# A change to a kernel

A Trainium2 kernel in Tile for eight cores. Each change is traced through the code before it is run; then its result is given, and at the end why.

## The reference

~~~python
import jax, jax.numpy as jnp
from jax import lax
import numpy as np
D_MODEL = 2048
BATCH = 1
SEQ = 512
DEPTH = 1
CHUNK = 64
D_MIX = D_MODEL
SB_HEADS = 8
SB_HEAD_DIM = 128
SB_WIDTH = SB_HEADS * SB_HEAD_DIM
SB_BLOCK = 128
SG_GROUPS = 8
SG_WIDTH = D_MIX - SB_WIDTH
SG_GROUP_DIM = SG_WIDTH // SG_GROUPS
SG_BLOCK = 128
IN_WIDTH = 3 * SB_WIDTH + 2 * SG_WIDTH
PEER_HEADS = 8
PEER_N_KEYS = 128
PEER_N_EXPERTS = PEER_N_KEYS * PEER_N_KEYS
PEER_KEY_DIM = 128
PEER_TOPK = 16
PEER_TOKEN_BLOCK = 128
RMS_EPS = 1e-6
kernel_name = 'hybrid_stickbreak_gmlp_peer'
def rms_norm(x, gain=None):
    xf = x.astype(jnp.float32)
    y = xf * lax.rsqrt(jnp.mean(xf * xf, axis=-1, keepdims=True) + RMS_EPS)
    if gain is not None:
        y = y * gain.astype(jnp.float32)
    return y.astype(x.dtype)
def stick_breaking_attention(q, k, v):
    b, s, h, d = q.shape
    scale = d ** -0.5
    outs = []
    for i in range(s // SB_BLOCK):
        start, end = i * SB_BLOCK, (i + 1) * SB_BLOCK
        z = jnp.einsum('bqhd,bkhd->bhqk', q[:, start:end], k[:, :end]).astype(jnp.float32) * scale
        t_pos = start + jnp.arange(SB_BLOCK)[:, None]
        s_pos = jnp.arange(end)[None, :]
        strict = s_pos < t_pos
        log_rem = jnp.where(strict, jax.nn.log_sigmoid(-z), 0.0)
        tail = lax.cumsum(log_rem, axis=3, reverse=True) - log_rem
        w = jnp.where(strict, jnp.exp(jax.nn.log_sigmoid(z) + tail), 0.0)
        outs.append(jnp.einsum('bhqk,bkhd->bqhd', w.astype(v.dtype), v[:, :end]))
    return jnp.concatenate(outs, axis=1)
def chunked_spatial_gating(u, v, w_s, b_s, g_v):
    b, s, g, c = u.shape
    n = s // SG_BLOCK
    chunk_id = jnp.arange(SG_BLOCK) // CHUNK
    mask = chunk_id[:, None] >= chunk_id[None, :]
    w = jnp.where(mask[None], w_s, 0.0).astype(v.dtype)
    vb = rms_norm(v, g_v).reshape(b, n, SG_BLOCK, g, c)
    mixed = jnp.einsum('gpq,bnqgc->bnpgc', w, vb) + b_s.T[None, None, :, :, None].astype(v.dtype)
    return u * mixed.reshape(b, s, g, c)
def peer_ffn(h, w_query, sub_keys, expert_u, expert_v):
    b, s, d = h.shape
    t = b * s
    hf = h.reshape(t, d)
    q = rms_norm((hf @ w_query).reshape(t, PEER_HEADS, 2 * PEER_KEY_DIM))
    q = q.reshape(t, PEER_HEADS, 2, PEER_KEY_DIM)
    s1 = jnp.einsum('thk,nk->thn', q[:, :, 0], sub_keys[0]).astype(jnp.float32)
    s2 = jnp.einsum('thk,nk->thn', q[:, :, 1], sub_keys[1]).astype(jnp.float32)
    v1, i1 = lax.top_k(s1, PEER_TOPK)
    v2, i2 = lax.top_k(s2, PEER_TOPK)
    n_cand = PEER_TOPK * PEER_TOPK
    cand_score = (v1[..., :, None] + v2[..., None, :]).reshape(t, PEER_HEADS, n_cand)
    cand_idx = (i1[..., :, None] * PEER_N_KEYS + i2[..., None, :]).reshape(t, PEER_HEADS, n_cand)
    top_score, top_pos = lax.top_k(cand_score, PEER_TOPK)
    expert_idx = jnp.take_along_axis(cand_idx, top_pos, axis=-1)
    gate = jax.nn.softmax(top_score, axis=-1)
    nb = t // PEER_TOKEN_BLOCK
    k_tot = PEER_HEADS * PEER_TOPK
    def block(args):
        hb, idx, gb = args
        u_sel = jnp.take(expert_u, idx, axis=0)
        act = jax.nn.gelu(jnp.einsum('tkd,td->tk', u_sel, hb).astype(jnp.float32), approximate=False) * gb
        v_sel = jnp.take(expert_v, idx, axis=0)
        return jnp.einsum('tk,tkd->td', act.astype(hb.dtype), v_sel)
    out = lax.map(block, (hf.reshape(nb, PEER_TOKEN_BLOCK, d),
                          expert_idx.reshape(nb, PEER_TOKEN_BLOCK, k_tot),
                          gate.reshape(nb, PEER_TOKEN_BLOCK, k_tot)))
    return out.reshape(b, s, d)
def setup_float32(seed: int = 0) -> dict:
    key = jax.random.key(0)
    ks = jax.random.split(key, 16)
    f32 = jnp.float32
    nrm = lambda k, shape, scale: jax.random.normal(k, shape, f32) * scale
    gain = lambda k, shape: 1.0 + 0.02 * jax.random.normal(k, shape, f32)
    return {
        'x': jax.random.normal(ks[0], (BATCH, SEQ, D_MODEL), f32),
        'norm_mix': gain(ks[1], (DEPTH, D_MODEL)),
        'w_in': nrm(ks[2], (DEPTH, D_MODEL, IN_WIDTH), D_MODEL ** -0.5),
        'q_norm': gain(ks[3], (DEPTH, SB_HEAD_DIM)),
        'k_norm': gain(ks[4], (DEPTH, SB_HEAD_DIM)),
        'sg_norm': gain(ks[5], (DEPTH, SG_GROUPS, SG_GROUP_DIM)),
        'sg_w': nrm(ks[6], (DEPTH, SG_GROUPS, SG_BLOCK, SG_BLOCK), SG_BLOCK ** -0.5),
        'sg_b': 1.0 + 0.1 * jax.random.normal(ks[7], (DEPTH, SG_GROUPS, SG_BLOCK), f32),
        'out_norm_sb': gain(ks[8], (DEPTH, SB_WIDTH)),
        'out_norm_sg': gain(ks[9], (DEPTH, SG_WIDTH)),
        'w_out': nrm(ks[10], (DEPTH, D_MIX, D_MODEL), D_MIX ** -0.5),
        'norm_ffn': gain(ks[11], (DEPTH, D_MODEL)),
        'peer_w_query': nrm(ks[12], (DEPTH, D_MODEL, PEER_HEADS * 2 * PEER_KEY_DIM), D_MODEL ** -0.5),
        'peer_sub_keys': nrm(ks[13], (DEPTH, 2, PEER_N_KEYS, PEER_KEY_DIM), PEER_KEY_DIM ** -0.5),
        'peer_u': nrm(ks[14], (DEPTH, PEER_N_EXPERTS, D_MODEL), D_MODEL ** -0.5),
        'peer_v': nrm(ks[15], (DEPTH, PEER_N_EXPERTS, D_MODEL), PEER_HEADS ** -0.5),
    }
def reference_float32(x, norm_mix, w_in, q_norm, k_norm, sg_norm, sg_w, sg_b, out_norm_sb, out_norm_sg,
              w_out, norm_ffn, peer_w_query, peer_sub_keys, peer_u, peer_v):
    b, s, _ = x.shape
    for layer in range(DEPTH):
        h = rms_norm(x, norm_mix[layer])
        proj = h @ w_in[layer]
        q, k, v, u_g, v_g = jnp.split(
            proj, [SB_WIDTH, 2 * SB_WIDTH, 3 * SB_WIDTH, 3 * SB_WIDTH + SG_WIDTH], axis=-1)
        q = rms_norm(q.reshape(b, s, SB_HEADS, SB_HEAD_DIM), q_norm[layer])
        k = rms_norm(k.reshape(b, s, SB_HEADS, SB_HEAD_DIM), k_norm[layer])
        v = v.reshape(b, s, SB_HEADS, SB_HEAD_DIM)
        y_sb = stick_breaking_attention(q, k, v).reshape(b, s, SB_WIDTH)
        u_g = jax.nn.gelu(u_g, approximate=False).reshape(b, s, SG_GROUPS, SG_GROUP_DIM)
        v_g = jax.nn.gelu(v_g, approximate=False).reshape(b, s, SG_GROUPS, SG_GROUP_DIM)
        y_sg = chunked_spatial_gating(u_g, v_g, sg_w[layer], sg_b[layer], sg_norm[layer]).reshape(b, s, SG_WIDTH)
        y = jnp.concatenate([rms_norm(y_sb, out_norm_sb[layer]), rms_norm(y_sg, out_norm_sg[layer])], axis=-1)
        x = x + y @ w_out[layer]
        h2 = rms_norm(x, norm_ffn[layer])
        x = x + peer_ffn(h2, peer_w_query[layer], peer_sub_keys[layer], peer_u[layer], peer_v[layer])
    return x
_drawn_inputs = setup_float32
def setup_float32(seed=0):
    import zlib
    import numpy as np
    out = dict(_drawn_inputs(seed))
    spreads = {}
    factors = {'q_norm': 5.451,
     'k_norm': 5.368,
     'sg_norm': 4.2,
     'out_norm_sb': 3.449,
     'out_norm_sg': 3.451,
     'norm_ffn': 3.034}
    for name, (base, spread) in spreads.items():
        noise = np.random.default_rng([zlib.crc32(name.encode()), seed]).standard_normal(out[name].shape)
        drawn = base * np.exp(spread * noise) if base else spread * noise
        out[name] = __import__('jax').numpy.asarray(drawn.astype(out[name].dtype))
    for name, factor in factors.items():
        out[name] = (out[name] * factor).astype(out[name].dtype)
    return out
def setup_inputs():
    return {k: jnp.asarray(v).astype(jnp.bfloat16) for k, v in setup_float32(0).items()}
def reference(**inputs):
    out = reference_float32(**{k: v.astype(jnp.float32) for k, v in inputs.items()})
    return jax.tree.map(lambda v: v.astype(jnp.bfloat16), out)
~~~

## The kernel

This version passes the check below. Parts that the changes do not touch are left out, as marked.

~~~python
from contextlib import ExitStack
import concourse.bass as bass
from concourse import mybir
from concourse.masks import make_identity
BF = mybir.dt.bfloat16
F32 = mybir.dt.float32
U32 = mybir.dt.uint32
AF = mybir.ActivationFunctionType
ALU = mybir.AluOpType
AX = mybir.AxisListType
GROUPS = [list(range(8))]
# ... lines 12 to 18 stand in the diff
        "w_out": (None, None, s),
        "peer_w_query": (None, None, s),
        "peer_u": (None, s, None),
        "peer_v": (None, s, None),
# ... lines 23 to 29 left out
def kernel(tc, ins, outs):
    nc = tc.nc
    out = outs[0]
    with ExitStack() as es:
        const = es.enter_context(tc.sbuf_pool(name="const", bufs=1))
        uvp = es.enter_context(tc.sbuf_pool(name="uvp", bufs=17))
        usp = es.enter_context(tc.sbuf_pool(name="usp", bufs=3))
        ph = es.enter_context(tc.sbuf_pool(name="ph", bufs=1))
        small = es.enter_context(tc.sbuf_pool(name="small", bufs=1))
# ... lines 39 to 44 stand in the diff
            return pst.tile([128, 1024], BF, name=name, tag="tp")
        def tpf(name):
            return pst.tile([128, 512], F32, name=name, tag="tp")
        def utp(name):
            return psu.tile([128, 1024], BF, name=name, tag="utp")
        def sm(shape, name, dt=F32):
            return small.tile(shape, dt, name=name, tag=name)
        pid = nc.sync.partition_id()
        xt = []
        for t in range(4):
# ... lines 55 to 62 stand in the diff
            w_c = ph.tile([128, 4, 640], BF, name=f"win{c}", offset=40 * KB + c * 5 * KB)
            win.append(w_c)
        def load_w(cols):
            for c in range(4):
                for s in cols:
# ... lines 68 to 80 stand in the diff
        nc.sync.dma_start(out=sgb[:], in_=ins["sg_b"][0, :, :])
        sgw = const.tile([128, 128], BF, name="sgw")
        nc.sync.dma_start(out=sgw[:], in_=ins["sg_w"][0, 0, :, :])
        skey = const.tile([128, 2, 128], BF, name="skey")
# ... lines 85 to 90 stand in the diff
        omask = const.tile([128, 8], F32, name="omask")
        nc.sync.dma_start(out=omask[:], in_=zsel[:, bass.ds(pid, 8)])
        ident = const.tile([128, 128], BF, name="ident")
        make_identity(nc, ident[:])
        identf = const.tile([128, 128], F32, name="identf")
        make_identity(nc, identf[:])
        ones = const.tile([128, 128], BF, name="ones")
# ... lines 98 to 106 stand in the diff
        nc.gpsimd.affine_select(out=strict[:], in_=onesf[:], pattern=[[1, 128]], compare_op=ALU.is_gt,
                                fill=0.0, base=0, channel_multiplier=-1)
        zeros = const.tile([128, 128], BF, name="zeros")
        nc.gpsimd.memset(zeros[:], 0.0)
        maskneg = const.tile([128, 128], BF, name="maskneg")
        nc.gpsimd.affine_select(out=maskneg[:], in_=zeros[:], pattern=[[1, 128]], compare_op=ALU.is_gt,
                                fill=-30000.0, base=0, channel_multiplier=-1)
# ... lines 114 to 122 left out
        def rstd_act(dst, src, scale):
            nc.scalar.activation(dst, src, AF.Ln, scale=scale, bias=eps[:, 0:1])
            nc.scalar.activation(dst, dst, AF.Exp, scale=-0.5)
        def hilo(pay, src, o=512, n=4):
            nc.vector.tensor_copy(pay[:, o:o + n], src)
            nc.vector.tensor_tensor(out=pay[:, o + n:o + 2 * n], in0=src, in1=pay[:, o:o + n], op=ALU.subtract)
# ... lines 129 to 139 stand in the diff
                for h in range(2):
                    for k in range(4):
                        kt = k4 * 4 + k
                        nc.tensor.transpose(tp[:, k * 256 + h * 128:k * 256 + h * 128 + 128],
                                            xt[2 * pr + h][:, kt * 128:(kt + 1) * 128], ident[:])
# ... lines 145 to 164 stand in the diff
            p = tpf(name + "P")
            for t in range(n):
                dg = pool(f"{name}dg{t}")
# ... lines 168 to 256 stand in the diff
            def send_y(src, gain, name, off):
                pay = att.tile([128, 520], BF, name=name + "pay")
                sq = att.tile([128, 512], BF, name=name + "ysq")
                nc.scalar.activation(sq[:], src, AF.Square)
                nc.vector.tensor_scalar(out=pay[:, 0:512], in0=src, scalar1=gain, scalar2=None, op0=ALU.mult)
                sp = tpf(name + "ss")
                for t in range(4):
                    nc.tensor.matmul(sp[:, t:t + 1], sq[:, t * 128:(t + 1) * 128], ones[:, 0:1], start=True, stop=True)
                hilo(pay, sp[:, 0:4])
                allv = ph.tile([128, 8, 520], BF, name=name + "all", offset=off)
                with tc.collective(replica_groups=GROUPS, shared_outs=[allv[:]], sems=1) as cc:
                    inc = cc.remote_dma_broadcast_einops(allv[:], pay[:], remote_sem=cc.sems[0],
# ... lines 269 to 305 stand in the diff
            nc.sync.dma_start(out=wq[:], in_=ins["peer_w_query"][0].rearrange("(k p) c -> p k c", p=128))
            def ystat(allv, name):
                rs = sm([128, 4], name)
# ... lines 309 to 314 left out
            for t in range(4):
                p = big(f"xP{t}")
                xP.append(p)
                for r in range(8):
                    nc.tensor.matmul(p[:, 0:256], ysg_all[:, r, t * 128:(t + 1) * 128], wo[:, 8 + r, :],
# ... lines 320 to 325 stand in the diff
            h2 = []
            for hf in range(2):
                h2p = tpb(f"h2p{hf}")
                for i in range(2):
                    t = 2 * hf + i
# ... lines 331 to 347 left out
                hilo(pay, ss2[:, 2 * hf:2 * hf + 2], 512, 2)
                h = ph.tile([128, 8, 516], BF, name=f"h2{hf}", offset=hf * 8256)
                with tc.collective(replica_groups=GROUPS, shared_outs=[h[:]], sems=1) as cc:
                    inc = cc.remote_dma_broadcast_einops(h[:], pay[:], remote_sem=cc.sems[0],
# ... lines 352 to 357 stand in the diff
            qa = [big("qa0"), big("qa1")]
            rs2 = sm([128, 4], "rs2")
            for hf in range(2):
                hs = slice(2 * hf, 2 * hf + 2)
                sumhilo(rs2[:, hs], h2[hf], 512, 2)
                rstd_act(rs2[:, hs], rs2[:, hs], 1.0 / 2048)
                rb = gb.tile([128, 256], BF, name=f"rb{hf}")
                bcast_rows(rb[:], rs2[:, hs], 2,
                           lambda nm: gb.tile([128, 128], F32, name=nm, tag="dg2", bufs=2), f"rb{hf}")
                for m in range(2):
# ... lines 368 to 373 stand in the diff
                                            in1=rb[:].unsqueeze(1).to_broadcast([128, 2, 256]), op=ALU.mult)
            qs = [None, None]
            qsq = [None, None]
            for m in range(2):
                qs[m] = ph.tile([128, 512], F32, name=f"qs{m}", offset=56 * KB + m * 2 * KB)
                qsq[m] = ph.tile([128, 512], BF, name=f"qsq{m}", offset=21 * KB + m * KB)
                if m == 0:
                    nc.vector.tensor_copy(qs[m][:], qa[m][:])
# ... lines 382 to 387 stand in the diff
                    nc.tensor.matmul(sP[m][:, t * 128:(t + 1) * 128], qs[m][:, t * 128:(t + 1) * 128], skT[:, m, :],
                                     start=True, stop=True)
            ssqP = tpf("ssqP")
# ... lines 391 to 394 left out
            ssq = sm([128, 4], "ssq")
            nc.scalar.copy(ssq[:], ssqP[:, 0:4])
            sc = sm([128, 4], "sc")
            nc.vector.tensor_tensor(out=sc[:], in0=rs2[:], in1=rs2[:], op=ALU.mult)
# ... lines 399 to 404 stand in the diff
                for t in range(4):
                    s_in = sP[m][:, t * 128:(t + 1) * 128]
                    wk = gb.tile([128, 128], F32, name="wk", bufs=2)
# ... lines 408 to 455 left out
            src = gb.tile([16, 8, 3, 64], BF, name="src")
            for q0, qn_ in ((0, 2), (2, 1)):
                tr = tpb(f"tr{q0}")
                for q in range(q0, q0 + qn_):
                    for t in range(4):
                        o = (q - q0) * 512 + t * 128
                        nc.tensor.transpose(tr[0:16, o:o + 128], trip[:, q, t * 16:(t + 1) * 16], ident[:])
# ... lines 463 to 468 stand in the diff
                                                     src[:].rearrange("p s q t -> p s (q t)"),
                                                     remote_sem=cc.sems[0], rearrange="R k S t -> S (R k) t")
                cc.wait_inc(cc.sems[0], inc, acquire=[rec[:]])
            gs = ph.tile([128, 128, 64], BF, name="gs", offset=40 * KB)
            for c in range(4):
# ... lines 474 to 476 left out
                nc.vector.tensor_tensor(out=oh2[:], in0=iota[:],
                                        in1=rec[:, 1, tsl].unsqueeze(1).to_broadcast([128, 128, 16]), op=ALU.is_equal)
                nc.vector.tensor_tensor(out=oh1[:], in0=iota[:],
# ... lines 480 to 487 stand in the diff
                    t0 = c * 16 + b * 4
                    dst = gs[:, :, t0:t0 + 4].rearrange("p i t -> p t i")
                    srcv = gp4[:].rearrange("p (t i) -> p t i", t=4)
# ... lines 491 to 494 left out
            grec = ph.tile([128, 8, 16, 64], BF, name="grec", offset=0)
            with tc.collective(replica_groups=GROUPS, shared_outs=[grec[:]], sems=1) as cc:
                inc = cc.remote_dma_broadcast_einops(
                    grec[:].rearrange("p r g t -> p r (g t)"),
# ... lines 499 to 535 stand in the diff
                    nd = d1 - d0
                    base = (t % 2) * 4 * KB + pi * 3 * KB
                    part = ph.tile([128, 8, nd, 64], BF, name=f"part{t}{pi}", offset=base)
                    for d in range(d0, d1):
# ... lines 540 to 543 left out
                        for i in range(2):
                            nc.vector.scalar_tensor_tensor(
                                out=part[:, 4 * i:4 * i + 4, d - d0, :],
                                in0=x1[:, t, :].rearrange("p (s f) -> p s f", s=4),
# ... lines 548 to 567 stand in the diff
~~~

## The check

Each version is built for the chip and then run in the instruction-level simulator with its race detector on. The run must end, and the outputs must be finite and agree with the reference within bounds. A version can fail by a data race, a semaphore race, a deadlock, NaN or inf, wrong values, a read of memory that it has not written, or a refusal by the build. The simulator fills memory that was never written with NaN and refuses most reads of bytes that still belong to an earlier tile. Tile gives a tile its slot at its first write; tiles of one tag take their slots in the order in which the code first writes them, while other ready work may be reordered; a deadlock over slots is found when the kernel is built.

## Change 1, to the kernel above

~~~diff
--- before.py
+++ after.py
@@ -12,7 +12,7 @@
 EPS = 1e-6
 NEG = -3.0e38
 KB = 1024
-AOFF = [0, 2048, 3584, 4608]
+ET = mybir.EngineType
 def input_shard_spec():
     s = ("core_a", "core_b", "hbm")
     return {
@@ -39,6 +39,7 @@
         psb = es.enter_context(tc.psum_pool(name="psb", bufs=5))
         pst = es.enter_context(tc.psum_pool(name="pst", bufs=1))
         psu = es.enter_context(tc.psum_pool(name="psu", bufs=2))
+        es.enter_context(tc.manual_schedule(engines={ET.PE, ET.DVE, ET.Activation}))
         def big(name):
             return psb.tile([128, 512], F32, name=name, tag="big")
         def tpb(name):
@@ -55,8 +56,10 @@
             x_t = ph.tile([128, 2048], BF, name=f"x{t}", offset=t * 4 * KB)
             nc.sync.dma_start(out=x_t[:], in_=ins["x"][0, t * 128:(t + 1) * 128, :])
             xt.append(x_t)
-        prow = const.tile([21, 128], BF, name="prow")
-        nc.scalar.dma_start(out=prow[0:16, :], in_=ins["norm_mix"].rearrange("o (k p) -> (o k) p", p=128))
+        prow = const.tile([16, 128], BF, name="prow")
+        prowq = const.tile([2, 128], BF, name="prowq")
+        prows = const.tile([3, 128], BF, name="prows")
+        nc.scalar.dma_start(out=prow[:], in_=ins["norm_mix"].rearrange("o (k p) -> (o k) p", p=128))
         win = []
         wn = ins["w_in"]
         for c in range(4):
@@ -68,13 +71,13 @@
                     src = wn[0, c * 512:(c + 1) * 512, bass.ds(pid * 128 + s * 1024, 128)]
                     nc.sync.dma_start(out=win[c][:, :, s * 128:(s + 1) * 128],
                                       in_=src.rearrange("(k p) c -> p k c", p=128))
-        load_w((3, 4))
-        nc.sync.dma_start(out=prow[16:17, :], in_=ins["q_norm"][:, :])
-        nc.sync.dma_start(out=prow[17:18, :], in_=ins["k_norm"][:, :])
-        nc.sync.dma_start(out=prow[18:19, :], in_=ins["sg_norm"][0, :, :])
-        nc.sync.dma_start(out=prow[19:20, :], in_=ins["out_norm_sb"][:, :])
-        nc.sync.dma_start(out=prow[20:21, :], in_=ins["out_norm_sg"][:, :])
-        load_w((0, 1, 2))
+        load_w((0,))
+        nc.sync.dma_start(out=prowq[0:1, :], in_=ins["q_norm"][:, :])
+        nc.sync.dma_start(out=prowq[1:2, :], in_=ins["k_norm"][:, :])
+        load_w((1, 4, 3, 2))
+        nc.sync.dma_start(out=prows[0:1, :], in_=ins["sg_norm"][0, :, :])
+        nc.sync.dma_start(out=prows[1:2, :], in_=ins["out_norm_sb"][:, :])
+        nc.sync.dma_start(out=prows[2:3, :], in_=ins["out_norm_sg"][:, :])
         nfrow = const.tile([1, 256], BF, name="nfrow")
         nc.sync.dma_start(out=nfrow[:], in_=ins["norm_ffn"][:, :])
         sgb = const.tile([1, 128], BF, name="sgb")
@@ -85,6 +88,10 @@
         nc.sync.dma_start(out=skey[:], in_=ins["peer_sub_keys"][0].rearrange("s n k -> n s k"))
         x_own = const.tile([128, 4, 256], BF, name="x_own")
         nc.sync.dma_start(out=x_own[:], in_=ins["x"][0, :, bass.ds(pid * 256, 256)].rearrange("(t p) c -> p t c", p=128))
+        def load_u(g):
+            us = usp.tile([128, 2048], BF, name="us", tag="us")
+            nc.sync.dma_start(out=us[:], in_=ins["peer_u"][0, g * 128:(g + 1) * 128, :])
+            return us
         zsel = const.tile([128, 15], F32, name="zsel")
         nc.vector.memset(zsel[:], 0.0)
         nc.vector.memset(zsel[:, 7:8], 1.0)
@@ -98,9 +105,9 @@
         nc.gpsimd.memset(ones[:], 1.0)
         onesf = const.tile([128, 128], F32, name="onesf")
         nc.gpsimd.memset(onesf[:], 1.0)
-        negones = const.tile([128, 128], F32, name="negones")
+        negones = const.tile([128, 128], BF, name="negones")
         nc.gpsimd.memset(negones[:], -1.0)
-        negtri = const.tile([128, 128], F32, name="negtri")
+        negtri = const.tile([128, 128], BF, name="negtri")
         nc.gpsimd.affine_select(out=negtri[:], in_=negones[:], pattern=[[-1, 128]], compare_op=ALU.is_ge,
                                 fill=0.0, base=0, channel_multiplier=1)
         strict = const.tile([128, 128], F32, name="strict")
@@ -129,11 +136,21 @@
         def sumhilo(dst, allv, o=512, n=4):
             v = allv[:, :, o:o + 2 * n].rearrange("p r (h t) -> p t h r", h=2)
             nc.vector.tensor_reduce(out=dst, in_=v, axis=AX.XY, op=ALU.add)
-        gp = utp("gp")
+        gp = tpb("gp")
         nc.tensor.transpose(gp[:, 0:16], prow[0:16, :], ident[0:16, 0:16])
         gmix = const.tile([128, 16], F32, name="gmix")
         nc.vector.tensor_copy(gmix[:], gp[:, 0:16])
+        ssx = sm([128, 8], "ssx")
+        rsx = sm([128, 4], "rsx")
+        junk = ph.tile([128, 1024], BF, name="junk", offset=20 * KB)
+        junk2 = ph.tile([128, 1024], BF, name="junk2", offset=22 * KB)
+        def xsq(t):
+            nc.scalar.activation(junk[:], xt[t][:, 0:1024], AF.Square, accum_out=ssx[:, t:t + 1])
+            nc.vector.scalar_tensor_tensor(out=junk2[:], in0=xt[t][:, 1024:2048], scalar=1.0,
+                                           in1=xt[t][:, 1024:2048], op0=ALU.mult, op1=ALU.mult,
+                                           accum_out=ssx[:, 4 + t:5 + t])
         hT = ph.tile([128, 16, 512], BF, name="hT", offset=24 * KB)
+        xsq(0)
         for pr in range(2):
             for k4 in range(4):
                 tp = utp(f"xT{pr}{k4}")
@@ -145,20 +162,15 @@
                 for k in range(4):
                     kt = k4 * 4 + k
                     dst = hT[:, kt, pr * 256:(pr + 1) * 256]
-                    if (k4 * 4 + k) % 5 < 3:
+                    if k % 2 == 0:
                         nc.vector.tensor_scalar(out=dst, in0=tp[:, k * 256:(k + 1) * 256],
                                                 scalar1=gmix[:, kt:kt + 1], scalar2=None, op0=ALU.mult)
                     else:
                         nc.scalar.activation(dst, tp[:, k * 256:(k + 1) * 256], AF.Copy, scale=gmix[:, kt:kt + 1])
-        ssx = sm([128, 8], "ssx")
-        rsx = sm([128, 4], "rsx")
-        junk = ph.tile([128, 1024], BF, name="junk", offset=20 * KB)
-        junk2 = ph.tile([128, 1024], BF, name="junk2", offset=22 * KB)
-        for t in range(4):
-            nc.scalar.activation(junk[:], xt[t][:, 0:1024], AF.Square, accum_out=ssx[:, t:t + 1])
-            nc.vector.scalar_tensor_tensor(out=junk2[:], in0=xt[t][:, 1024:2048], scalar=1.0,
-                                           in1=xt[t][:, 1024:2048], op0=ALU.mult, op1=ALU.mult,
-                                           accum_out=ssx[:, 4 + t:5 + t])
+            if pr == 0:
+                xsq(1)
+        xsq(2)
+        xsq(3)
         nc.vector.tensor_tensor(out=rsx[:], in0=ssx[:, 0:4], in1=ssx[:, 4:8], op=ALU.add)
         rstd_act(rsx[:], rsx[:], 1.0 / 2048)
         def bcast_rows(dst, col, n, pool, name):
@@ -168,89 +180,168 @@
                 nc.vector.tensor_scalar(out=dg[:], in0=identf[:], scalar1=col[:, t:t + 1], scalar2=None, op0=ALU.mult)
                 nc.tensor.matmul(p[:, t * 128:(t + 1) * 128], onesf[:], dg[:], start=True, stop=True)
             nc.vector.tensor_copy(dst, p[:, 0:n * 128])
-        gp2 = tpb("gp2")
-        nc.tensor.transpose(gp2[:, 0:21], prow[0:21, :], ident[0:21, 0:21])
-        gains = const.tile([128, 21], F32, name="gains")
-        nc.vector.tensor_copy(gains[:], gp2[:, 0:21])
-        gq = const.tile([128, 1], F32, name="gq")
-        nc.vector.tensor_scalar(out=gq[:], in0=gains[:, 16:17], scalar1=128.0 ** -0.5, scalar2=None, op0=ALU.mult)
-        wTp = tpb("wTp")
-        nc.tensor.transpose(wTp[:, 0:128], sgw[:], ident[:])
-        nc.tensor.transpose(wTp[:, 128:256], skey[:, 0, :], ident[:])
-        nc.tensor.transpose(wTp[:, 256:384], skey[:, 1, :], ident[:])
-        sgwT = const.tile([128, 128], BF, name="sgwT")
-        nc.vector.tensor_copy(sgwT[:], wTp[:, 0:128])
-        nc.vector.memset(sgwT[64:128, 0:64], 0.0)
-        skT = const.tile([128, 2, 128], F32, name="skT")
-        nc.vector.tensor_copy(skT[:].rearrange("p s n -> p (s n)"), wTp[:, 128:384])
-        bBp = tpf("bBp")
-        nc.tensor.matmul(bBp[:, 0:128], ones[0:1, :], sgb[0:1, :], start=True, stop=True)
-        nc.tensor.matmul(bBp[:, 128:384], ones[0:1, :], nfrow[0:1, :], start=True, stop=True)
-        bB = const.tile([128, 384], F32, name="bB")
-        nc.vector.tensor_copy(bB[:], bBp[:, 0:384])
+        ut = []
+        ust = [load_u(g) for g in range(16)]
+        fills = [0, None]
+        def fill(n):
+            for _ in range(n):
+                i = fills[0]
+                if i >= 32:
+                    return
+                g, hf = i // 2, i % 2
+                if hf == 0:
+                    ut.append(uvp.tile([128, 16, 128], BF, name="ut", tag="uv"))
+                tp = utp(f"ut{g}{hf}")
+                for k in range(8):
+                    kt = hf * 8 + k
+                    nc.tensor.transpose(tp[:, k * 128:(k + 1) * 128], ust[g][:, kt * 128:(kt + 1) * 128], ident[:])
+                dst = ut[g][:, hf * 8:(hf + 1) * 8, :].rearrange("p k e -> p (k e)")
+                if i % 5 in (1, 3):
+                    nc.scalar.copy(dst, tp[:])
+                else:
+                    nc.vector.tensor_copy(dst, tp[:])
+                fills[0] += 1
         def wcol(kt, s, n=1):
             return win[kt // 4][:, kt % 4, s * 128:(s + n) * 128]
         with tc.sbuf_pool(name="att", bufs=1) as att:
-            uP = big("uP")
-            gP = big("gP")
-            for kt in range(16):
-                nc.tensor.matmul(uP[:], wcol(kt, 3), hT[:, kt, :], start=kt == 0, stop=kt == 15)
-            for t in range(4):
+            def projT(s_, name):
+                p = big(name)
                 for kt in range(16):
-                    nc.tensor.matmul(gP[:, t * 128:(t + 1) * 128], hT[:, kt, t * 128:(t + 1) * 128], wcol(kt, 4),
-                                     start=kt == 0, stop=kt == 15)
+                    nc.tensor.matmul(p[:], wcol(kt, s_), hT[:, kt, :], start=kt == 0, stop=kt == 15)
+                return p
+            def projt(s_, name):
+                p = big(name)
+                for t in range(4):
+                    for kt in range(16):
+                        nc.tensor.matmul(p[:, t * 128:(t + 1) * 128], hT[:, kt, t * 128:(t + 1) * 128], wcol(kt, s_),
+                                         start=kt == 0, stop=kt == 15)
+                return p
+            qP = projT(0, "qP")
+            gpq = utp("gpq")
+            nc.tensor.transpose(gpq[:, 0:2], prowq[0:2, :], ident[0:2, 0:2])
+            gqk = const.tile([128, 2], F32, name="gqk")
+            nc.vector.tensor_copy(gqk[:], gpq[:, 0:2])
+            nc.vector.tensor_scalar(out=gqk[:, 0:1], in0=gqk[:, 0:1], scalar1=128.0 ** -0.5, scalar2=None, op0=ALU.mult)
             rbx = ph.tile([128, 512], F32, name="rbx", offset=17 * KB)
             bcast_rows(rbx[:], rsx, 4, lambda nm: att.tile([128, 128], F32, name=nm, tag="dgx", bufs=2), "rbx")
-            us_ = ph.tile([128, 512], F32, name="us_", offset=20 * KB)
-            nc.vector.tensor_tensor(out=us_[:], in0=uP[:], in1=rbx[:], op=ALU.mult)
-            uT = att.tile([128, 512], BF, name="uT")
-            nc.scalar.activation(uT[:], us_[:], AF.Gelu)
-            vg = att.tile([128, 512], F32, name="vg")
-            for t in range(4):
-                nc.scalar.activation(vg[:, t * 128:(t + 1) * 128], gP[:, t * 128:(t + 1) * 128], AF.Gelu,
-                                     scale=rsx[:, t:t + 1])
-            def qk(s_, gain, name):
-                src = big(name + "P")
-                for kt in range(16):
-                    nc.tensor.matmul(src[:], wcol(kt, s_), hT[:, kt, :], start=kt == 0, stop=kt == 15)
+            kP = projT(1, "kP")
+            def qk1(src, name):
                 qx = ph.tile([128, 512], F32, name=name + "x", offset=(12 if name == "q" else 14) * KB)
                 nc.vector.tensor_tensor(out=qx[:], in0=src[:], in1=rbx[:], op=ALU.mult)
                 sq = att.tile([128, 512], BF, name=name + "sq")
                 nc.scalar.activation(sq[:], qx[:], AF.Square)
-                ms = big(name + "ms")
+                ms = tpf(name + "ms")
                 nc.tensor.matmul(ms[:], ones[:], sq[:], start=True, stop=True)
+                return qx, ms
+            def qk2(qx, ms, gain, name):
                 rs = att.tile([128, 512], F32, name="qkrs", bufs=2)
                 rstd_act(rs[:], ms[:], 1.0 / 128)
                 dst = att.tile([128, 512], F32, name=name + "n")
                 nc.vector.scalar_tensor_tensor(out=dst[:], in0=qx[:], scalar=gain, in1=rs[:],
                                                op0=ALU.mult, op1=ALU.mult)
                 return dst
-            qn = qk(0, gq[:, 0:1], "q")
-            kn = qk(1, gains[:, 17:18], "k")
-            vP = big("vP")
+            qn = qk2(*qk1(qP, "q"), gqk[:, 0:1], "q")
+            gP = projt(4, "gP")
+            kn = qk2(*qk1(kP, "k"), gqk[:, 1:2], "k")
+            z0 = big("z0")
+            z13 = big("z13")
+            z2 = psu.tile([128, 512], F32, name="z2", tag="utp")
+            zv = [z0[:, 0:512], z13[:, 0:384], z2[:, 0:256], z13[:, 384:512]]
+            grp = [(z13, 512, ((0, 128), (384, 512))), (z0, 512, ((0, 128),)), (z2, 256, ((0, 128),))]
+            uP = None
+            for j in (3, 1, 0, 2):
+                nc.tensor.matmul(zv[j], kn[:, j * 128:(j + 1) * 128], qn[:, j * 128:512], start=True, stop=True)
+            uP = projT(3, "uP")
+            vP = projt(2, "vP")
+            sph = [None] * 3
+            spl = [None] * 3
+            ab = [None] * 3
+            spf = [None] * 3
+            def nabs(i):
+                z_, n, _ = grp[i]
+                ab[i] = ph.tile([128, n], F32, name=f"ab{i}", offset=i * 2 * KB)
+                nc.scalar.activation(ab[i][:], z_[:, 0:n], AF.Abs)
+                nc.scalar.activation(ab[i][:], ab[i][:], AF.Exp, scale=-1.0)
+                nc.scalar.activation(ab[i][:], ab[i][:], AF.Ln, bias=1.0)
+            def spl_(i):
+                z_, n, diag = grp[i]
+                f = ph.tile([128, n], F32, name=f"sp{i}", offset=6 * KB + i * 2 * KB)
+                nc.vector.scalar_tensor_tensor(out=f[:], in0=z_[:, 0:n], scalar=0.0, in1=ab[i][:],
+                                               op0=ALU.max, op1=ALU.add)
+                for a, b in diag:
+                    nc.vector.tensor_tensor(out=f[:, a:b], in0=f[:, a:b], in1=strict[:], op=ALU.mult)
+                sph[i] = att.tile([128, n], BF, name=f"sph{i}")
+                spl[i] = att.tile([128, n], BF, name=f"spl{i}")
+                nc.vector.tensor_copy(sph[i][:], f[:])
+                nc.vector.tensor_tensor(out=spl[i][:], in0=f[:], in1=sph[i][:], op=ALU.subtract)
+            nabs(0)
+            nabs(1)
+            spl_(0)
+            nabs(2)
+            spl_(1)
+            spl_(2)
+            hv = [[sph[1][:, 0:512], spl[1][:, 0:512]], [sph[0][:, 0:384], spl[0][:, 0:384]],
+                  [sph[2][:, 0:256], spl[2][:, 0:256]], [sph[0][:, 384:512], spl[0][:, 384:512]]]
+            us_ = ph.tile([128, 512], F32, name="us_", offset=20 * KB)
+            nc.vector.tensor_tensor(out=us_[:], in0=uP[:], in1=rbx[:], op=ALU.mult)
+            vg = att.tile([128, 512], F32, name="vg")
             for t in range(4):
-                for kt in range(16):
-                    nc.tensor.matmul(vP[:, t * 128:(t + 1) * 128], hT[:, kt, t * 128:(t + 1) * 128], wcol(kt, 2),
-                                     start=kt == 0, stop=kt == 15)
-            vv = att.tile([128, 512], BF, name="vv")
-            nc.vector.tensor_tensor(out=vv[:].rearrange("p (t c) -> p t c", t=4),
-                                    in0=vP[:].rearrange("p (t c) -> p t c", t=4),
-                                    in1=rsx[:].unsqueeze(2).to_broadcast([128, 4, 128]), op=ALU.mult)
+                nc.scalar.activation(vg[:, t * 128:(t + 1) * 128], gP[:, t * 128:(t + 1) * 128], AF.Gelu,
+                                     scale=rsx[:, t:t + 1])
+            uT = att.tile([128, 512], BF, name="uT")
+            nc.scalar.activation(uT[:], us_[:], AF.Gelu)
             ssv = sm([128, 4], "ssv")
             vsq = ph.tile([128, 512], F32, name="vsq", offset=22 * KB)
             nc.vector.tensor_tensor(out=vsq[:], in0=vg[:], in1=vg[:], op=ALU.mult)
             nc.vector.tensor_reduce(out=ssv[:], in_=vsq[:].rearrange("p (t c) -> p t c", t=4), axis=AX.X, op=ALU.add)
             rsv = sm([128, 4], "rsv")
             rstd_act(rsv[:], ssv[:], 1.0 / 128)
+            gp2 = tpb("gp2")
+            nc.tensor.transpose(gp2[:, 0:3], prows[0:3, :], ident[0:3, 0:3])
+            nc.tensor.transpose(gp2[:, 128:256], sgw[:], ident[:])
+            nc.tensor.transpose(gp2[:, 256:384], skey[:, 0, :], ident[:])
+            nc.tensor.transpose(gp2[:, 384:512], skey[:, 1, :], ident[:])
+            gains = const.tile([128, 3], F32, name="gains")
+            nc.vector.tensor_copy(gains[:], gp2[:, 0:3])
+            sgwT = const.tile([128, 128], BF, name="sgwT")
+            nc.vector.tensor_copy(sgwT[:], gp2[:, 128:256])
+            nc.vector.memset(sgwT[64:128, 0:64], 0.0)
+            skT = const.tile([128, 2, 128], F32, name="skT")
+            nc.vector.tensor_copy(skT[:].rearrange("p s n -> p (s n)"), gp2[:, 256:512])
+            bBp = tpf("bBp")
+            nc.tensor.matmul(bBp[:, 0:128], ones[0:1, :], sgb[0:1, :], start=True, stop=True)
+            nc.tensor.matmul(bBp[:, 128:384], ones[0:1, :], nfrow[0:1, :], start=True, stop=True)
+            bB = const.tile([128, 384], F32, name="bB")
+            nc.vector.tensor_copy(bB[:], bBp[:, 0:384])
+            wj = [None] * 4
+            for j in (3, 2, 1, 0):
+                n = 512 - 128 * j
+                z_ = zv[j]
+                nc.tensor.matmul(z_[:, 0:128], ident[:], maskneg[:], start=False, stop=False, skip_group_check=True)
+                for jj in range(3, j, -1):
+                    for p in range(2):
+                        nc.tensor.matmul(z_[:, 128 * (jj - j):n], negones[:], hv[jj][p], start=False, stop=False,
+                                         skip_group_check=True)
+                for p in range(2):
+                    nc.tensor.matmul(z_[:, 0:n], negtri[:], hv[j][p], start=False, stop=p == 1, skip_group_check=True)
+                wj[j] = att.tile([128, n], BF, name=f"w{j}")
+                nc.scalar.activation(wj[j][:], z_[:, 0:n], AF.Exp)
             vb = att.tile([128, 4, 128], BF, name="vb")
             nc.vector.tensor_tensor(out=vb[:], in0=vg[:].rearrange("p (t c) -> p t c", t=4),
                                     in1=rsv[:].unsqueeze(2).to_broadcast([128, 4, 128]), op=ALU.mult)
             mP = big("mP")
             for t in range(4):
                 nc.tensor.matmul(mP[:, t * 128:(t + 1) * 128], vb[:, t, :], sgwT[:], start=True, stop=True)
+            vv = att.tile([128, 512], BF, name="vv")
+            nc.vector.tensor_tensor(out=vv[:].rearrange("p (t c) -> p t c", t=4),
+                                    in0=vP[:].rearrange("p (t c) -> p t c", t=4),
+                                    in1=rsx[:].unsqueeze(2).to_broadcast([128, 4, 128]), op=ALU.mult)
+            yP = big("yP")
+            for j in range(4):
+                nc.tensor.matmul(yP[:, j * 128:512], vv[:, j * 128:(j + 1) * 128], wj[j][:], start=j == 0, stop=j == 3)
             ysg = att.tile([128, 512], F32, name="ysg")
             nc.vector.scalar_tensor_tensor(out=ysg[:].rearrange("p (t c) -> p t c", t=4),
-                                           in0=mP[:].rearrange("p (t c) -> p t c", t=4), scalar=gains[:, 18:19],
+                                           in0=mP[:].rearrange("p (t c) -> p t c", t=4), scalar=gains[:, 0:1],
                                            in1=bB[:, 0:128].unsqueeze(1).to_broadcast([128, 4, 128]),
                                            op0=ALU.mult, op1=ALU.add)
             nc.vector.tensor_tensor(out=ysg[:], in0=ysg[:], in1=uT[:], op=ALU.mult)
@@ -269,37 +360,9 @@
                                                          repeat="R p f -> S p R f")
                     cc.wait_inc(cc.sems[0], inc, acquire=[allv[:]])
                 return allv
-            ysg_all = send_y(ysg[:], gains[:, 20:21], "sg", 60 * KB)
-            zb = [None] * 4
-            sp = [None] * 4
-            for j in (3, 2, 1, 0):
-                n = 512 - 128 * j
-                zb[j] = big(f"z{j}")
-                nc.tensor.matmul(zb[j][:, 0:n], kn[:, j * 128:(j + 1) * 128], qn[:, j * 128:512], start=True, stop=True)
-            for j in (3, 2, 1, 0):
-                n = 512 - 128 * j
-                ab = ph.tile([128, n], F32, name=f"ab{j}", offset=AOFF[j])
-                nc.scalar.activation(ab[:], zb[j][:, 0:n], AF.Abs)
-                nc.scalar.activation(ab[:], ab[:], AF.Exp, scale=-1.0)
-                nc.scalar.activation(ab[:], ab[:], AF.Ln, bias=1.0)
-                sp[j] = ph.tile([128, n], F32, name=f"sp{j}", offset=6 * KB + AOFF[j])
-                nc.vector.scalar_tensor_tensor(out=sp[j][:], in0=zb[j][:, 0:n], scalar=0.0, in1=ab[:],
-                                               op0=ALU.max, op1=ALU.add)
-                nc.vector.tensor_tensor(out=sp[j][:, 0:128], in0=sp[j][:, 0:128], in1=strict[:], op=ALU.mult)
-            wj = [None] * 4
-            for j in (3, 2, 1, 0):
-                n = 512 - 128 * j
-                nc.tensor.matmul(zb[j][:, 0:128], ident[:], maskneg[:], start=False, stop=False, skip_group_check=True)
-                for jj in range(3, j, -1):
-                    nc.tensor.matmul(zb[j][:, 128 * (jj - j):n], negones[:], sp[jj][:], start=False, stop=False,
-                                     skip_group_check=True)
-                nc.tensor.matmul(zb[j][:, 0:n], negtri[:], sp[j][:], start=False, stop=True, skip_group_check=True)
-                wj[j] = att.tile([128, n], BF, name=f"w{j}")
-                nc.scalar.activation(wj[j][:], zb[j][:, 0:n], AF.Exp)
-            yP = big("yP")
-            for j in range(4):
-                nc.tensor.matmul(yP[:, j * 128:512], vv[:, j * 128:(j + 1) * 128], wj[j][:], start=j == 0, stop=j == 3)
-            ysb_all = send_y(yP[:], gains[:, 19:20], "sb", 69 * KB)
+            ysg_all = send_y(ysg[:], gains[:, 2:3], "sg", 60 * KB)
+            ysb_all = send_y(yP[:], gains[:, 1:2], "sb", 69 * KB)
+            fill(6)
             wo = ph.tile([128, 16, 256], BF, name="wo", offset=40 * KB)
             nc.sync.dma_start(out=wo[:], in_=ins["w_out"][0].rearrange("(k p) c -> p k c", p=128))
             wq = ph.tile([128, 16, 256], BF, name="wq", offset=48 * KB)
@@ -320,6 +383,7 @@
                                      start=r == 0, stop=r == 7)
                 nc.vector.scalar_tensor_tensor(out=x1t[:, t, :], in0=p[:, 0:256], scalar=rs_sg[:, t:t + 1],
                                                in1=x_own[:, t, :], op0=ALU.mult, op1=ALU.add)
+            fill(8)
             rs_sb = ystat(ysb_all, "rssb")
             x1 = const.tile([128, 4, 256], BF, name="x1")
             ss2 = sm([128, 4], "ss2")
@@ -352,6 +416,7 @@
                                                          repeat="R p f -> S p R f")
                     cc.wait_inc(cc.sems[0], inc, acquire=[h[:]])
                 h2.append(h)
+            fill(10)
         kts = [(r, j) for r in range(8) for j in range(2)]
         h2s = ph.tile([128, 16, 512], BF, name="h2s", offset=60 * KB)
         with tc.sbuf_pool(name="gb", bufs=1) as gb:
@@ -368,6 +433,7 @@
                     for i, (r, j) in enumerate(kts):
                         nc.tensor.matmul(qa[m][:, hf * 256:(hf + 1) * 256], wq[:, 2 * r + j, m * 128:(m + 1) * 128],
                                          h2[hf][:, r, j * 256:(j + 1) * 256], start=i == 0, stop=i == 15)
+                fill(4)
                 for r in range(8):
                     nc.vector.tensor_tensor(out=h2s[:, 2 * r:2 * r + 2, hf * 256:(hf + 1) * 256],
                                             in0=h2[hf][:, r, 0:512].rearrange("p (j t) -> p j t", j=2),
@@ -382,6 +448,13 @@
                 else:
                     nc.scalar.copy(qs[m][:], qa[m][:])
                 nc.scalar.activation(qsq[m][:], qa[m][:], AF.Square)
+            fill(32)
+            act = ph.tile([128, 16, 512], BF, name="act", offset=24 * KB)
+            def ustage(g):
+                ap_ = big(f"a{g}")
+                for i in range(16):
+                    nc.tensor.matmul(ap_[:], ut[g][:, i, :], h2s[:, i, :], start=i == 0, stop=i == 15)
+                nc.scalar.activation(act[:, g, :], ap_[:], AF.Gelu)
             sP = [big("s1P"), big("s2P")]
             for m in range(2):
                 for t in range(4):
@@ -399,6 +472,8 @@
             nc.vector.tensor_tensor(out=sc[:], in0=sc[:], in1=ssq[:, 0:4], op=ALU.mult)
             rstd_act(sc[:], sc[:], 1.0 / 256)
             nc.vector.tensor_tensor(out=sc[:], in0=sc[:], in1=rs2[:], op=ALU.mult)
+            for g in range(7):
+                ustage(g)
             tv = gb.tile([128, 2, 4, 16], F32, name="tv")
             ti = gb.tile([128, 2, 4, 16], U32, name="ti")
             for m in range(2):
@@ -463,6 +538,7 @@
                 for q in range(q0, q0 + qn_):
                     nc.vector.tensor_copy(src[:, :, q, :],
                                           tr[0:16, (q - q0) * 512:(q - q0 + 1) * 512].rearrange("p (s t) -> p s t", s=8))
+            ustage(7)
             rec = gb.tile([128, 3, 64], BF, name="rec")
             with tc.collective(replica_groups=GROUPS, shared_outs=[rec[:]], sems=1) as cc:
                 inc = cc.remote_dma_broadcast_einops(rec[:].rearrange("p q t -> p (q t)"),
@@ -480,8 +556,9 @@
                                         in1=rec[:, 0, tsl].unsqueeze(1).to_broadcast([128, 128, 16]), op=ALU.is_equal)
                 nc.vector.tensor_tensor(out=oh1[:], in0=oh1[:],
                                         in1=rec[:, 2, tsl].unsqueeze(1).to_broadcast([128, 128, 16]), op=ALU.mult)
+                ustage(8 + c)
                 for b in range(4):
-                    gp4 = big(f"gp{c}{b}")
+                    gp4 = psu.tile([128, 512], F32, name=f"gp{c}{b}", tag="utp")
                     for i in range(4):
                         t = b * 4 + i
                         nc.tensor.matmul(gp4[:, i * 128:(i + 1) * 128], oh2[:, :, t], oh1[:, :, t], start=True, stop=True)
@@ -499,37 +576,33 @@
                     gs[:].rearrange("p (s g) t -> p s (g t)", s=8),
                     remote_sem=cc.sems[0], rearrange="R p S f -> S p R f")
                 cc.wait_inc(cc.sems[0], inc, acquire=[grec[:]])
-            act = ph.tile([128, 16, 512], BF, name="act", offset=24 * KB)
-            ut = []
-            for g in range(16):
-                us = usp.tile([128, 2048], BF, name="us", tag="us")
-                nc.sync.dma_start(out=us[:], in_=ins["peer_u"][0, g * 128:(g + 1) * 128, :])
-                u_g = uvp.tile([128, 16, 128], BF, name="ut", tag="uv")
-                for hf in range(2):
-                    tp = utp(f"ut{g}{hf}")
-                    for k in range(8):
-                        kt = hf * 8 + k
-                        nc.tensor.transpose(tp[:, k * 128:(k + 1) * 128], us[:, kt * 128:(kt + 1) * 128], ident[:])
-                    dst = u_g[:, hf * 8:(hf + 1) * 8, :].rearrange("p k e -> p (k e)")
-                    if (2 * g + hf) % 3 == 2:
-                        nc.scalar.copy(dst, tp[:])
-                    else:
-                        nc.vector.tensor_copy(dst, tp[:])
-                ut.append(u_g)
-            for g in range(16):
-                ap_ = big(f"a{g}")
-                for i in range(16):
-                    nc.tensor.matmul(ap_[:], ut[g][:, i, :], h2s[:, i, :], start=i == 0, stop=i == 15)
-                nc.scalar.activation(act[:, g, :], ap_[:], AF.Gelu)
+            for g in range(12, 16):
+                ustage(g)
             vt = []
             for g in range(16):
                 v_g = uvp.tile([128, 2048], BF, name="vt", tag="uv")
                 nc.sync.dma_start(out=v_g[:], in_=ins["peer_v"][0, g * 128:(g + 1) * 128, :])
                 vt.append(v_g)
-            for t in range(4):
-                av = act[:, :, t * 128:(t + 1) * 128].rearrange("p g (r t) -> p r g t", r=2)
-                for r in range(2):
-                    nc.vector.tensor_tensor(out=av[:, r], in0=av[:, r], in1=grec[:, 2 * t + r, :, :], op=ALU.mult)
+            for g in range(16):
+                nc.vector.tensor_tensor(out=act[:, g, :].rearrange("p (r t) -> p r t", r=8),
+                                        in0=act[:, g, :].rearrange("p (r t) -> p r t", r=8),
+                                        in1=grec[:, :, g, :], op=ALU.mult)
+            pend = []
+            def finish_piece():
+                t, pi, d0, d1, base, rcv = pend.pop(0)
+                nd = d1 - d0
+                oc = ph.tile([128, nd * 64], BF, name=f"oc{t}{pi}", offset=56 * KB + t * 512 + d0 * 128)
+                with nc.allow_low_precision("summed in fp32, rounded once"):
+                    nc.vector.tensor_reduce(out=oc[:], in_=rcv[:].rearrange("p r f -> p f r"), axis=AX.X, op=ALU.add)
+                orow = ph.tile([128, 8, nd, 64], BF, name=f"orow{t}{pi}", offset=40 * KB + base)
+                with tc.collective(replica_groups=GROUPS, shared_outs=[orow[:]], sems=1) as cc:
+                    inc = cc.remote_dma_broadcast_einops(orow[:].rearrange("p s d f -> p s (d f)"), oc[:],
+                                                         remote_sem=cc.sems[0], repeat="R p f -> S p R f")
+                    cc.wait_inc(cc.sems[0], inc, acquire=[orow[:]])
+                for d in range(d0, d1):
+                    nc.sync.dma_start(
+                        out=out[0, t * 128:(t + 1) * 128, d * 512:(d + 1) * 512].rearrange("p (s f) -> p s f", s=8),
+                        in_=orow[:, :, d - d0, :])
             for t in range(4):
                 pieces = ((0, 4),) if t < 3 else ((0, 3), (3, 4))
                 for pi, (d0, d1) in enumerate(pieces):
@@ -548,20 +621,13 @@
                                 scalar=omask[:, 7 - 2 * d - i:8 - 2 * d - i],
                                 in1=op[:, i * 256:(i + 1) * 256].rearrange("p (s f) -> p s f", s=4),
                                 op0=ALU.mult, op1=ALU.add)
+                        if pend and pi == 0:
+                            finish_piece()
                     rcv = ph.tile([128, 8, nd * 64], BF, name=f"rcv{t}{pi}", offset=8 * KB + base)
                     with tc.collective(replica_groups=GROUPS, shared_outs=[rcv[:]], sems=1) as cc:
                         inc = cc.remote_dma_broadcast_einops(rcv[:], part[:].rearrange("p s d f -> p s (d f)"),
                                                              remote_sem=cc.sems[0], rearrange="R p S f -> S p R f")
                         cc.wait_inc(cc.sems[0], inc, acquire=[rcv[:]])
-                    oc = ph.tile([128, nd * 64], BF, name=f"oc{t}{pi}", offset=56 * KB + t * 512 + pi * 384)
-                    with nc.allow_low_precision("summed in fp32, rounded once"):
-                        nc.vector.tensor_reduce(out=oc[:], in_=rcv[:].rearrange("p r f -> p f r"), axis=AX.X, op=ALU.add)
-                    orow = ph.tile([128, 8, nd, 64], BF, name=f"orow{t}{pi}", offset=40 * KB + base)
-                    with tc.collective(replica_groups=GROUPS, shared_outs=[orow[:]], sems=1) as cc:
-                        inc = cc.remote_dma_broadcast_einops(orow[:].rearrange("p s d f -> p s (d f)"), oc[:],
-                                                             remote_sem=cc.sems[0], repeat="R p f -> S p R f")
-                        cc.wait_inc(cc.sems[0], inc, acquire=[orow[:]])
-                    for d in range(d0, d1):
-                        nc.sync.dma_start(
-                            out=out[0, t * 128:(t + 1) * 128, d * 512:(d + 1) * 512].rearrange("p (s f) -> p s f", s=8),
-                            in_=orow[:, :, d - d0, :])
+                    pend.append((t, pi, d0, d1, base, rcv))
+            while pend:
+                finish_piece()
~~~

### Trace

1. The hunks, in order.
 - `AOFF` goes and `ET` arrives.
 - `manual_schedule` covers PE, DVE and Activation.
 - `prow` splits into `prow`, `prowq` and `prows`, and the `load_w` order changes.
 - `load_u` is added on tag "us" (3 slots).
 - `negones` and `negtri` become BF.
 - `gp` moves to tag "tp", and `xsq` calls are spread over the transposes.
 - `fill` is added: tag "uv" (17 slots), tag "utp" (2 banks).
 - The projections, q/k norms and scores are rewritten. The scores sit in `z0`, `z13` and `z2`, and softplus is split into `sph`/`spl`.
 - The `send_y` calls move, and `fill` calls are added.
 - `ustage` moves forward, `gp4` moves to "utp", and the gating multiply is per `g`.
 - `finish_piece` is delayed by one piece.

2. Small rows. `prowq[0:2]` receives both norm rows before the transpose into `gpq[:, 0:2]`. `gqk` column 0 is q scaled by 128^-0.5 and column 1 is k. `prows` has sg, sb, sg-out in rows 0, 1, 2, and the uses are `gains[:, 0:1]`, `gains[:, 1:2]` and `gains[:, 2:3]` for sg_norm, out_norm_sb and out_norm_sg. The names and columns agree. `gp2` columns 128:256, 256:384 and 384:512 match the copies to `sgwT` and `skT`.

3. Can the up-front loads of `us` deadlock? `us0..us2` fill the three slots, and `us3` waits for the transposes of `us0`, which sit in `fill(6)` (g = 0, 1, 2). SP is not among the manually ordered engines, so the DMAs of `wo` and `wq`, written later in the code, may pass a load that is waiting for a slot. The fill counts are 6 + 8 + 10 + 2·4 = 32, so all 16 `ut` exist before `ustage(0)`, and `fill(32)` adds nothing. `vt0` takes uv slot 17 and `vt1` takes the slot of `ut0`, which is released after `ustage(0)`. No cycle appears.

4. "big" has 5 slots. The first writes come in the order qP, kP, gP, z13 (j = 3 writes it first), z0; uP then needs qP freed, which `qx` for q does earlier. vP needs kP freed, which `qk1(kP, "k")` does. mP and yP take the slots of gP (freed by the four Gelus) and uP (freed by `us_`). While top-k holds the two `sP` tiles, the `a{g}` tiles rotate over the other three. "tp" (1 slot) runs gp, rbxP, qms, kms, gp2, bBp, each read before the next is written. `z2` holds one of two "utp" banks until `w2`; no other "utp" tile is requested before `fill(6)`. PSUM stays at 5 + 1 + 2 = 8 banks.

5. `ph` overlays. `ab0..2` lie at 0, 2 and 4 KiB and `sp0..2` at 6, 8 and 10 KiB (ending at 11), below `qx` at 12 and `kx` at 14. They cover `x` tiles whose last readers, `xsq(3)` and the transposes, come earlier. `us_` (20–22) and `vsq` (22–24) replace `junk` and `junk2`. `act` (24–40) lies on the bytes of `hT`, whose last reader is `vP`, and of `x1t` and other tiles written there in between. These orders follow from tile accesses that Tile tracks.

6. The scores share banks. `z13` is `[128, 512]` F32, 2 KiB, one bank. `zv[1]` is `z13[:, 0:384]` and `zv[3]` is `z13[:, 384:512]`. The loop is `for j in (3, 1, 0, 2):` with `start=True, stop=True`. Later accumulation runs with `start=False`. Does the start for j = 1 disturb j = 3? By hand:
 - j = 3: columns 384:512 are written and their bits set.
 - j = 1: `start=True` into the same bank. The Trainium skill's page on PSUM says that such a matmul clears the written-bits over the whole 2 KiB bank on the quadrants written, not merely over the columns it writes. It leaves the data in place. The output covers 128 partitions, so all four quadrants are cleared. Afterwards bits are set only on columns 0:384.
 - j = 0 goes to `z0` and j = 2 to `z2`, other banks.

 Columns 384:512 therefore keep the right data with clear bits.

7. Reads before accumulation are unharmed. `nabs(0)` and `spl_(0)` read all of `z13` as data, so `sph[0]`/`spl[0]` are right for both blocks. Vector and scalar reads change no bit, and no TensorE write to that bank falls between step 6 and the `wj` loop.

8. The `wj` loop starts with j = 3, n = 128, `z_ = z13[:, 384:512]`. Its first matmul is `nc.tensor.matmul(z_[:, 0:128], ident[:], maskneg[:], start=False, ...)`. The bits are clear there, so it overwrites: the bank holds `maskneg` alone (0 or -30000), and z is lost. The `range(3, 3, -1)` loop is empty. The two `negtri` matmuls then add -softplus sums, since the bits are now set. `w3` becomes exp(mask − sum) in place of exp(z + mask − sum). `skip_group_check=True` is passed on these matmuls, and the skill says the chip raises no error for cleared bits.

9. Could another schedule avoid it? PE is in the manual list, and every matmul concerned is on PE. The j = 1 start lies before the `wj` loop in code order and has no later restore. If 1 ran before 3 instead, block 1 would lose its bits in the same way. The fault holds on either order.

10. The other blocks. j = 2 in `z2`, j = 1 in columns 0:384 (bits set by its own start) and j = 0 in `z0` each accumulate properly. `hv[3]` is correct. So the damage is confined to keys 384–511 against queries 384–511.

11. Size of the error. q and k norms carry factors near 5.45 and 5.37, so z has a spread near 29. A key near the query with z about -29 has softplus near 0, and its weight should be about e^-29, but becomes about 1. A key with z about +29 should get about 1 and gets about e^-29. Each value is finite, because sums of softplus are non-negative and the mask is very negative. The diagonal block's weights in 128 of 512 rows are wrong at order one, then pass through the norm and `w_out` into x, and through PEER's expert choice. Normalisation does not undo this.

12. Remaining places. `gp4` in "utp" starts after all fills. Its four column groups each finish in one matmul, so cleared bits do not matter. The gating slice `act[:, g, :]` as (r t) with `grec[:, :, g, :]` gives shape 128×8×64 on each side. `finish_piece` runs for t − 1 inside trip t, with the last two after the loop; the base alternates 0 and 4 KiB, so `rcv0` is reduced before `rcv2` is written. `oc` at `d0 * 128` with d0 = 3 is 384, equal to the old `pi * 384`. Space: the `att` growth from `sph`/`spl` is about 5 KiB; the total cannot be formed with lines left out.

13. The deadlock and overlay suspicions close. The shared bank of `z13` does not: block 3's scores are overwritten on every schedule considered, with no error raised. The forecast is finite wrong values in the last quarter of the sequence.

Verdict before the run: it gives wrong values (chance of passing: 10 in 100).

### Result

The version gave wrong values.

~~~text
AssertionError: relative error 4.760294e-01 > 2e-2
assert 0.476029377074141 < 0.02
~~~

## Trying a fix

Steps 6 to 8 found this fault: the `j = 1` start in bank `z13` clears block 3's bits. The relative error 4.760294e-01 against 2e-2 is the finite wrong result expected there. A repair needs one start in that bank, on `j = 3`, issued first.

~~~diff
--- before.py
+++ after.py
@@ -251,5 +251,6 @@
             uP = None
             for j in (3, 1, 0, 2):
-                nc.tensor.matmul(zv[j], kn[:, j * 128:(j + 1) * 128], qn[:, j * 128:512], start=True, stop=True)
+                nc.tensor.matmul(zv[j], kn[:, j * 128:(j + 1) * 128], qn[:, j * 128:512], start=j != 1, stop=True,
+                                 skip_group_check=j == 1)
             uP = projT(3, "uP")
             vP = projt(2, "vP")
~~~

The start for `j = 3` clears all 512 columns of `z13`. The `j = 1` matmul then overwrites columns 0:384 and sets their bits, leaving block 3's bits set, so `maskneg` is added to the scores. This rests on 3 before 1 in the manual PE order. The flag matches the later accumulating matmuls. Slots and space stay as they were. The remaining risk is a second numerical fault hidden in the large change, which looks unlikely. Chance of passing: 88 in 100.

The patched version passed the check.

The pass confirms that one start, on `j = 3`, keeps block 3's scores. The patched version was not run on a chip. The patch cures the fault and gives up nothing: both blocks still share `z13`, and no order is added. "A repair needs one start in that bank" is too strict, since a bank for each block also keeps the bits. No other printed place shows the slip.

## Why change 1 failed

The deciding rule comes from the Trainium skill's page on PSUM: on trn2 a `first_mm` matmul clears the written-bits of the whole 2 KiB bank on the quadrants that it writes. A later matmul without it overwrites where the bit is clear. By that page a chip would lose the scores too, with no error. Before the change each `zb[j]` had its own `big` bank, so no start could reach another block.

The trace in hindsight. Step 6 decided it, with steps 7 and 8 carrying the cleared bits to the overwritten scores. Step 12 is wrong in one detail: "the base alternates 0 and 4 KiB" leaves out the last piece, whose base is 4 KiB + 1 × 3 KiB = 7 KiB. Step 13's "on every schedule considered" is too wide: in the order that step 9 considers, 1 before 3, block 1 would lose its scores and block 3 would keep them. The fill count of 32, the eight PSUM banks and the 5 KiB of `sph`/`spl` recount correctly. Step 3 rested on Tile letting SP's DMAs pass a load that waits for a slot; the patched version leaves those loads alone and passes, so they do not deadlock, in the build or in the run. Its pass also covers the overlays of step 5 and the delayed pieces. No second fault showed. The space total stayed open in the trace, and the build accepted it.

To carry over. When a change packs two accumulating blocks into one PSUM bank, check every `start=True` matmul in that bank and quadrant against blocks that will still be added to: on trn2 it clears their written-bits even where its columns are disjoint, and the next `start=False` matmul overwrites them.
